# A change to a kernel

A Trainium2 kernel in Tile for eight cores. Each change is traced through the code before it is run; then its result is given, and at the end why.

## The inputs

From the reference program:

~~~python
D_MODEL = 1024
BATCH = 1
SEQ = 256
DEPTH = 2
N_EVEN = (DEPTH + 1) // 2
N_ODD = DEPTH // 2
N_Q_HEADS = 8
N_KV_HEADS = 2
HEAD_DIM = 64
Q_GROUP = N_Q_HEADS // N_KV_HEADS
WINDOW = 128
ATTN_BLOCK = 128
ALIBI_MAX = 8.0
CONV_WIDTH_B = D_MODEL // 2
CONV_GROUPS_B = 8
CONV_K_B = 3
Q_DIM = N_Q_HEADS * HEAD_DIM
KV_DIM = N_KV_HEADS * HEAD_DIM
EVEN_IN = Q_DIM + 2 * KV_DIM + 3 * CONV_WIDTH_B
EVEN_MIX = Q_DIM + CONV_WIDTH_B
EVEN_SPLITS = (Q_DIM, Q_DIM + KV_DIM, Q_DIM + 2 * KV_DIM, Q_DIM + 2 * KV_DIM + CONV_WIDTH_B, Q_DIM + 2 * KV_DIM + 2 * CONV_WIDTH_B)
LRU_WIDTH = D_MODEL
LRU_HEADS = 8
LRU_HEAD_DIM = LRU_WIDTH // LRU_HEADS
CONV_K_C = 4
LRU_C = 8.0
D_FF = (D_MODEL * 7) // 2
N_EXPERTS = 8
TOP_K = 2
MOE_BLOCK = 128
NORM_EPS = 1e-6
NEG_INF = -1e30
kernel_name = 'hybrid_swa_shortconv_rglru_moe'
~~~

## The kernel

This version passes the check below.

~~~python
import concourse.bass as bass
from concourse import mybir
ACT = mybir.ActivationFunctionType
ALU = mybir.AluOpType
AX = mybir.AxisListType
BF = mybir.dt.bfloat16
F32 = mybir.dt.float32
U32 = mybir.dt.uint32
C8 = ("core_a", "core_b", "hbm")
NEG = -1e30
CAP = 96
CAP2 = 256 - CAP
EPS = 1e-6
NMW = 54
CA = 768
N1, N2, N3, N4 = 10, 3, 11, 4
def input_shard_spec():
    return {
        "hy_conv_w": (None, None, C8),
        "hy_w_out": (None, None, C8),
        "rg_conv_w": (None, None, C8),
        "rg_conv_b": (None, C8),
        "rg_gate_a_w": (None, C8, None, None),
        "rg_gate_a_b": (None, C8),
        "rg_gate_x_w": (None, C8, None, None),
        "rg_gate_x_b": (None, C8),
        "rg_lambda": (None, C8),
        "rg_w_out": (None, None, C8),
        "ffn_w_gate": (None, None, C8),
        "ffn_w_up": (None, None, C8),
        "ffn_w_down": (None, C8, None),
        "moe_router": (None, C8, None),
        "moe_w_gate": (None, C8, None, None),
        "moe_w_up": (None, C8, None, None),
        "moe_w_down": (None, C8, None, None),
    }
def kernel(tc, ins, outs):
    nc = tc.nc
    pid = nc.partition_id()
    with (
        tc.tile_pool(name="const", bufs=1) as cp,
        tc.tile_pool(name="wts", bufs=1) as wp,
        tc.tile_pool(name="act", bufs=1) as ap,
        tc.tile_pool(name="tmp", bufs=2) as tp,
        tc.tile_pool(name="moew", bufs=NMW) as mp,
        tc.tile_pool(name="psa", bufs=7, space=bass.MemoryType.PSUM) as pp,
        tc.tile_pool(name="psb", bufs=1, space=bass.MemoryType.PSUM) as pq,
        tc.manual_schedule(),
    ):
        body(tc, nc, pid, ins, outs, cp, wp, ap, tp, mp, pp, pq)
def body(tc, nc, pid, ins, outs, cp, wp, ap, tp, mp, pp, pq):
    V, S, G, T = nc.vector, nc.scalar, nc.gpsimd, nc.tensor
    ld, ld2 = nc.sync, nc.scalar
    def bank(name="bank", shape=(128, 512)):
        return pp.tile(list(shape), F32, name=name, tag="bank")
    def after(dma, inst):
        tc.add_manual_dep(dma.ins, inst.ins.name, mybir.DependencyInfo(mybir.DependencyClass.Sync, mybir.DependencyReason.DATA), reason="stream")
    iop = cp.tile([128, 128], F32, name="iop")
    G.iota(iop[:], pattern=[[1, 128]], base=0, channel_multiplier=-1, allow_small_or_imprecise_dtypes=True)
    io8 = cp.tile([128, 8], F32, name="io8")
    G.iota(io8[:], pattern=[[1, 8]], base=0, channel_multiplier=0, allow_small_or_imprecise_dtypes=True)
    io96 = cp.tile([128, CAP], F32, name="io96")
    G.iota(io96[:], pattern=[[1, CAP]], base=0, channel_multiplier=0, allow_small_or_imprecise_dtypes=True)
    va = cp.tile([16, 128], BF, name="va")
    vb = cp.tile([64, 128], BF, name="vb")
    V.memset(vb[:], 0.0)
    ld2.dma_start(out=va[:], in_=ins["norm_mix"].rearrange("l (k p) -> (l k) p", p=128))
    x = ins["x"]
    xt = tp.tile([128, 2, 1024], BF, name="xt", tag="big", bufs=3)
    for t in range(2):
        ld.dma_start(out=xt[:, t], in_=x[0, t * 128:t * 128 + 128])
    w_in = ins["hy_w_in"]
    def mw(name, k, n):
        t = mp.tile([128, 1024], BF, name=name, tag="mw")
        return t[:, 0:k * n].rearrange("p (k n) -> p k n", k=k)
    wqk, wvv, wcb, wuu = mw("wqk", 8, 128), mw("wvv", 8, 64), mw("wcb", 8, 128), mw("wuu", 8, 64)
    kvo = (pid // 4) * 64
    w_src = w_in[0].rearrange("(k p) f -> p k f", p=128)
    for dst, off in ((wqk[:, :, 0:64], pid * 64), (wqk[:, :, 64:128], kvo + 512), (wvv, kvo + 640),
                     (wcb[:, :, 0:64], pid * 64 + 1280), (wcb[:, :, 64:128], pid * 64 + 768), (wuu, pid * 64 + 1792)):
        ld.dma_start(out=dst, in_=w_src[:, :, bass.ds(off, 64)])
    sk = cp.tile([128, 8], BF, name="sk")
    G.dma_start(out=sk[:], in_=ins["hy_sinks"][0:1, :].broadcast_to([128, 8]))
    G.dma_start(out=vb[16:17, 0:64], in_=ins["hy_q_gain"][:, :])
    G.dma_start(out=vb[16:17, 64:128], in_=ins["hy_k_gain"][:, :])
    G.dma_start(out=vb[17:20, 0:64], in_=ins["hy_conv_w"][0])
    G.dma_start(out=vb[8:9, :], in_=ins["norm_ffn"][0:1, bass.ds(pid * 128, 128)])
    G.dma_start(out=vb[9:10, :], in_=ins["norm_mix"][1:2, bass.ds(pid * 128, 128)])
    G.dma_start(out=vb[10:11, :], in_=ins["norm_ffn"][1:2, bass.ds(pid * 128, 128)])
    vc = cp.tile([16, 128], BF, name="vc")
    V.memset(vc[:], 0.0)
    G.dma_start(out=vc[8:16, :], in_=ins["norm_ffn"][1].rearrange("(k p) -> k p", p=128))
    G.dma_start(out=vc[0:4, :], in_=ins["rg_conv_w"][0])
    G.dma_start(out=vc[4:5, :], in_=ins["rg_conv_b"][:, :])
    G.dma_start(out=vc[5:6, :], in_=ins["rg_gate_a_b"][:, :])
    G.dma_start(out=vc[6:7, :], in_=ins["rg_gate_x_b"][:, :])
    G.dma_start(out=vc[7:8, :], in_=ins["rg_lambda"][:, :])
    xo = ap.tile([128, 2, 128], BF, name="xo")
    ld.dma_start(out=xo[:], in_=x[0].rearrange("(t p) d -> p t d", p=128)[:, :, bass.ds(pid * 128, 128)])
    wo = mw("wo", 8, 128)
    w_out = ins["hy_w_out"]
    ld.dma_start(out=wo[64:128], in_=w_out[0, 0:512].rearrange("(r p) d -> p r d", p=64))
    ld.dma_start(out=wo[0:64], in_=w_out[0, 512:1024].rearrange("(r p) d -> p r d", p=64))
    fgu = {(j, h): mw(f"fgu{j}{h}", 2, 448) for h in range(4) for j in range(2)}
    ftl = mw("ftl", 8, 128)
    fd = [mw(f"fd{i}", 1, 1024)[:, 0] for i in range(4)]
    wr = wp.tile([128, 8], BF, name="wr")
    rix, riy = mw("rix", 8, 128), mw("riy", 8, 128)
    gw = wp.tile([128, 2, 128], BF, name="gw")
    rout = mw("rout", 8, 128)
    r_src = ins["rg_w_in"][0].rearrange("(k p) f -> p k f", p=128)
    G.dma_start(out=wr[:], in_=ins["moe_router"][0])
    def load_ffn(j, h):
        return [ld.dma_start(out=fgu[(j, h)], in_=ins[("ffn_w_gate", "ffn_w_up")[j]][0][h * 256:(h + 1) * 256].rearrange("(k p) f -> p k f", p=128))]
    def load_fd():
        return [ld.dma_start(out=fd[0][0:64], in_=ins["ffn_w_down"][0][384:448])] + [
            ld.dma_start(out=fd[i], in_=ins["ffn_w_down"][0][i * 128 - 128:i * 128]) for i in (1, 2, 3)]
    def load_rg():
        return [
            ld.dma_start(out=rix, in_=r_src[:, :, bass.ds(pid * 128 + 1024, 128)]),
            ld.dma_start(out=riy, in_=r_src[:, :, bass.ds(pid * 128, 128)]),
        ]
    def load_rout():
        return [
            ld.dma_start(out=gw[:, 0, :], in_=ins["rg_gate_a_w"][0, 0]),
            ld.dma_start(out=gw[:, 1, :], in_=ins["rg_gate_x_w"][0, 0]),
            ld.dma_start(out=rout, in_=ins["rg_w_out"][0].rearrange("(r p) d -> p r d", p=128))]
    for h in range(4):
        load_ffn(0, h)
        load_ffn(1, h)
    mgu, mda, mdb = {}, {}, {}
    queue = [(kind, c, h) for c in range(14) for kind in "gu" for h in range(2)]
    queue += [("a", f, 0) for f in range(28)] + [("b", f, 0) for f in range(7)]
    wdn = ins["moe_w_down"][0, 0]
    def stream(n, inst):
        for _ in range(min(n, len(queue))):
            kind, c, h = queue.pop(0)
            t = mp.tile([128, 1024], BF, name=f"mw_{kind}{c}_{h}", tag="mw")
            if kind == "a":
                v = mda[c] = t[:, 0:CA]
                src = wdn[c * 128:(c + 1) * 128, 0:CA]
            elif kind == "b":
                v = mdb[c] = t[:].rearrange("p (k d) -> p k d", k=4)
                src = wdn[c * 512:(c + 1) * 512, CA:1024].rearrange("(k p) d -> p k d", p=128)
            else:
                v = mgu[(kind, c, h)] = t[:].rearrange("p (k f) -> p k f", k=4)
                src = ins["moe_w_gate" if kind == "g" else "moe_w_up"][0, 0][h * 512:h * 512 + 512, c * 256:(c + 1) * 256].rearrange("(k p) f -> p k f", p=128)
            d = ld.dma_start(out=v, in_=src)
            if inst is not None:
                after(d, inst)
    warm_t = cp.tile([128, 512], BF, name="warm_t")
    V.memset(warm_t[:], 0.0)
    warm_p = pq.tile([128, 512], F32, name="warm_p")
    def warm(n):
        i = None
        for _ in range(n):
            i = T.matmul(warm_p[:], warm_t[:, 0:128], warm_t[:], start=True, stop=True)
        return i
    epst = cp.tile([128, 1], F32, name="epst")
    V.memset(epst[:], EPS)
    scr = cp.tile([128, 2], F32, name="scr")
    V.memset(scr[:], 1.0)
    def preload(func, dep=None):
        S.activation(out=scr[:, 0:1], in_=scr[:, 1:2] if dep is None else dep, func=func, scale=0.0, bias=1.0)
    RS = ACT.Abs_reciprocal_sqrt
    preload(RS)
    warm(6)
    idf = cp.tile([128, 128], F32, name="idf")
    V.tensor_scalar(out=idf[:], in0=iop[:], scalar1=0.0, scalar2=None, op0=ALU.is_equal)
    idb = cp.tile([128, 128], BF, name="idb")
    V.tensor_copy(out=idb[:], in_=idf[:])
    ones = cp.tile([128, 128], BF, name="ones")
    V.memset(ones[:], 1.0)
    blk = cp.tile([128, 128], BF, name="blk")
    V.memset(blk[:], 0.0)
    V.memset(blk[0:64, 0:64], 1.0 / 64)
    V.memset(blk[64:128, 64:128], 1.0 / 64)
    sl8 = cp.tile([128, 8], F32, name="sl8")
    for h in range(8):
        V.memset(sl8[:, h:h + 1], -(2.0 ** -(h + 1)))
    nsl = cp.tile([128, 1], F32, name="nsl")
    V.tensor_copy(out=nsl[:], in_=sl8[:, bass.ds(pid, 1)])
    dif = tp.tile([128, 384], F32, name="dif", tag="dif", bufs=3)
    V.tensor_scalar(out=dif[:, 0:128], in0=iop[:], scalar1=-1.0, scalar2=None, op0=ALU.mult)
    V.tensor_scalar(out=dif[:, 128:256], in0=iop[:], scalar1=-1.0, scalar2=128.0, op0=ALU.mult, op1=ALU.add)
    inv = tp.tile([128, 384], F32, name="inv", tag="dif", bufs=3)
    V.tensor_scalar(out=inv[:, 0:128], in0=dif[:, 0:128], scalar1=0.0, scalar2=NEG, op0=ALU.is_lt, op1=ALU.mult)
    V.tensor_scalar(out=inv[:, 128:256], in0=dif[:, 128:256], scalar1=127.5, scalar2=NEG, op0=ALU.is_gt, op1=ALU.mult)
    bias = cp.tile([128, 384], BF, name="bias")
    V.scalar_tensor_tensor(out=bias[:, 0:256], in0=dif[:, 0:256], scalar=nsl[:], in1=inv[:, 0:256], op0=ALU.mult, op1=ALU.add)
    G.tensor_copy(out=bias[:, 256:384], in_=bias[:, 0:128])
    vps = bank("vps")
    T.matmul(vps[:, 0:16], va[:], idb[0:16, 0:16], start=True, stop=True)
    vT = cp.tile([128, 96], F32, name="vT")
    V.tensor_copy(out=vT[:, 0:16], in_=vps[:, 0:16])
    gmix0 = vT[:, 0:8]
    def ex(name, shape=(128, 8, 256), dt=BF):
        return ap.tile(list(shape), dt, name=name)
    bufa, bufb = ex("bufa"), ex("bufb")
    mixall, x1all, ffrcv, x2all, yall, x3all, mrcv = (bufa, bufb) * 3 + (bufa,)
    lgall = ex("lgall", (128, 8, 18), F32)
    ss1all = ex("ss1all", (128, 8, 2), F32)
    ss2all = ex("ss2all", (128, 8, 2), F32)
    finv = ex("finv", (128, 2, 1024))
    dests = [bufa, bufb, finv, lgall, ss1all, ss2all]
    with tc.collective(replica_groups=[list(range(8))], shared_outs=[d[:] for d in dests], sems=13) as cc:
        nsem = [0]
        def gather(dst, src, pat="R p f -> S p R f"):
            sem = cc.sems[nsem[0]]
            nsem[0] += 1
            inc = cc.remote_dma_broadcast_einops(dst, src, remote_sem=sem, repeat=pat)
            return lambda: cc.wait_inc(sem, inc, acquire=[dst])
        def a2a(dst, src):
            sem = cc.sems[nsem[0]]
            nsem[0] += 1
            inc = cc.remote_dma_broadcast_einops(dst, src, remote_sem=sem, rearrange="R p S f -> S p R f")
            return lambda: cc.wait_inc(sem, inc, acquire=[dst])
        def f32t(name, n=256, p=128):
            return tp.tile([p, n], F32, name=name, tag="f32t", bufs=10)
        def bcast_mm(dst, col):
            T.matmul(dst, col.broadcast_to([128, 128]), idf[:], start=True, stop=True)
        def ss_send(xT, dst, nm):
            sq = ap.tile([128, 256], BF, name="sq" + nm)
            S.activation(out=sq[:], in_=xT[:], func=ACT.Square, scale=1.0 / 32)
            ps = bank("ssp" + nm)
            warm(2)
            for t in range(2):
                T.matmul(ps[:, t:t + 1], sq[:, t * 128:t * 128 + 128], ones[:, 0:1], start=True, stop=True)
            ssl = ap.tile([128, 2], F32, name="ssl" + nm)
            si = V.tensor_copy(out=ssl[:], in_=ps[:, 0:2])
            return gather(dst[:], ssl[:]), si
        def ss_rstd(dst, nm):
            sst = ap.tile([128, 2], F32, name="sst" + nm)
            V.tensor_reduce(out=sst[:], in_=dst[:].rearrange("p r f -> p f r"), axis=AX.X, op=ALU.add)
            rs = ap.tile([128, 2], F32, name="rst" + nm)
            S.activation(out=rs[:], in_=sst[:], func=RS, bias=epst[:])
            return rs
        ss = ap.tile([128, 2], F32, name="ss")
        junk = tp.tile([128, 2, 1024], BF, name="junk", tag="big", bufs=3)
        for t in range(2):
            S.activation(out=junk[:, t], in_=xt[:, t], func=ACT.Square, scale=1.0 / 32, accum_out=ss[:, t:t + 1])
        rs0 = ap.tile([128, 2], F32, name="rs0")
        S.activation(out=rs0[:], in_=ss[:], func=RS, bias=epst[:])
        hT = tp.tile([128, 8, 256], BF, name="hT", tag="big", bufs=3)
        tps = [bank(f"tps{i}") for i in range(4)]
        for t in range(2):
            for k in range(8):
                o = (k % 2) * 256 + t * 128
                T.matmul(tps[k // 2][:, o:o + 128], xt[:, t, k * 128:(k + 1) * 128], idb[:], start=True, stop=True)
        def hT_v(k, n):
            V.tensor_tensor(out=hT[:, k:k + n], in0=tps[k // 2][:, (k % 2) * 256:(k % 2) * 256 + n * 256].rearrange("p (a b) -> p a b", a=n),
                            in1=gmix0[:, k:k + n].unsqueeze(2).broadcast_to([128, n, 256]), op=ALU.mult)
        def hT_s(k):
            S.activation(out=hT[:, k], in_=tps[k // 2][:, (k % 2) * 256:(k % 2) * 256 + 256], func=ACT.Copy, scale=gmix0[:, k:k + 1])
        hT_v(0, 2)
        hT_s(6)
        hT_v(2, 2)
        hT_s(7)
        hT_s(5)
        hT_v(4, 1)
        e1 = ap.tile([128, 2], F32, name="e1")
        V.tensor_scalar(out=e1[:], in0=ss[:], scalar1=EPS, scalar2=EPS, op0=ALU.add, op1=ALU.mult)
        rb = bank("rb0")
        for t in range(2):
            bcast_mm(rb[:, t * 128:t * 128 + 128], rs0[:, t:t + 1])
        qk = bank("qkps")
        for i, k in enumerate((0, 1, 6, 7, 2, 3, 5, 4)):
            T.matmul(qk[:, 0:256], wqk[:, k], hT[:, k], start=i == 0, stop=i == 7)
        sqk = ap.tile([128, 256], BF, name="sqk")
        S.activation(out=sqk[:], in_=qk[:, 0:256], func=ACT.Square)
        mqk = bank("mqk")
        for t in range(2):
            T.matmul(mqk[:, t * 128:t * 128 + 128], e1[:, t:t + 1].broadcast_to([128, 128]), idf[:], start=t == 0, stop=False, skip_group_check=True)
        T.matmul(mqk[:, 0:256], blk[:], sqk[:], start=False, stop=True, skip_group_check=True)
        vbp = bank("vbp")
        T.matmul(vbp[:, 0:64], vb[:], idb[0:64, 0:64], start=True, stop=True)
        vps2 = bank("vvps")
        for t in range(2):
            for k in range(8):
                T.matmul(vps2[:, t * 64:t * 64 + 64], hT[:, k, t * 128:t * 128 + 128], wvv[:, k], start=k == 0, stop=k == 7)
        rbc = ap.tile([64, 256], F32, name="rbc")
        V.tensor_copy(out=rbc[:], in_=rb[0:64, 0:256])
        V.tensor_copy(out=vT[:, 16:80], in_=vbp[:, 0:64])
        gf0, gm1, gf1o = vT[:, 24:25], vT[:, 25:26], vT[:, 26:27]
        qkg = vT[:, 32:33]
        V.tensor_scalar(out=vT[0:64, 32:33], in0=vT[0:64, 32:33], scalar1=0.125, scalar2=None, op0=ALU.mult)
        rbc2 = ap.tile([64, 256], F32, name="rbc2")
        G.tensor_tensor(out=rbc2[:], in0=rbc[:], in1=rbc[:], op=ALU.mult)
        rqk = f32t("rqk", 256, 128)
        S.activation(out=rqk[:], in_=mqk[:, 0:256], func=RS)
        preload(ACT.Exp, rqk[:, 0:1])
        vv = ap.tile([128, 2, 64], BF, name="vv")
        for t in range(2):
            S.activation(out=vv[:, t], in_=vps2[:, t * 64:t * 64 + 64], func=ACT.Copy, scale=rs0[:, t:t + 1])
        qT = ap.tile([64, 256], BF, name="qT")
        kT = ap.tile([64, 256], BF, name="kT")
        V.scalar_tensor_tensor(out=qT[:], in0=qk[0:64, 0:256], scalar=qkg[0:64], in1=rqk[0:64], op0=ALU.mult, op1=ALU.mult)
        V.scalar_tensor_tensor(out=kT[:], in0=qk[64:128, 0:256], scalar=qkg[64:128], in1=rqk[64:128], op0=ALU.mult, op1=ALU.mult)
        cb = bank("cbps")
        for k in range(8):
            T.matmul(cb[:, 0:256], wcb[:, k], hT[:, k], start=k == 0, stop=k == 7)
        sc = bank("scps")
        T.matmul(sc[:, 0:128], idb[:], bias[:, 0:128], start=True, stop=False)
        T.matmul(sc[:, 0:128], qT[:, 0:128], kT[:, 0:128], start=False, stop=True)
        T.matmul(sc[:, 128:384], idb[:], bias[:, 128:384], start=True, stop=False)
        T.matmul(sc[:, 128:384], qT[:, 128:256], kT[:, 0:256], start=False, stop=True)
        cu_ = bank("cups")
        for k in range(8):
            T.matmul(cu_[0:64, 0:256], wuu[:, k], hT[:, k], start=k == 0, stop=k == 7)
        warm(4)
        sink = cp.tile([128, 1], F32, name="sink")
        V.tensor_copy(out=sink[:], in_=sk[:, bass.ds(pid, 1)])
        nm = ap.tile([128, 2], F32, name="nm")
        V.reduce_max(out=nm[:, 0:1], in_=sc[:, 0:128], axis=AX.X)
        V.reduce_max(out=nm[:, 1:2], in_=sc[:, 128:384], axis=AX.X)
        V.tensor_scalar(out=nm[:], in0=nm[:], scalar1=sink[:], scalar2=-1.0, op0=ALU.max, op1=ALU.mult)
        gb = f32t("gb", 256, 64)
        V.tensor_tensor(out=gb[:], in0=cb[64:128, 0:256], in1=rbc[:], op=ALU.mult)
        p = ap.tile([128, 384], BF, name="p")
        den = ap.tile([128, 2], F32, name="den")
        es = ap.tile([128, 2], F32, name="es")
        S.activation(out=p[:, 0:128], in_=sc[:, 0:128], func=ACT.Exp, bias=nm[:, 0:1], accum_out=den[:, 0:1])
        S.activation(out=p[:, 128:384], in_=sc[:, 128:384], func=ACT.Exp, bias=nm[:, 1:2], accum_out=den[:, 1:2])
        S.activation(out=es[:], in_=nm[:], func=ACT.Exp, bias=sink[:])
        cw = ap.tile([64, 3, 64], BF, name="cw")
        for j in range(3):
            V.tensor_scalar(out=cw[:, j], in0=idf[0:64, 0:64], scalar1=vT[0:64, 33 + j:34 + j], scalar2=None, op0=ALU.mult)
        uT = f32t("uT", 256, 64)
        V.tensor_tensor(out=uT[:], in0=cu_[0:64, 0:256], in1=rbc2[:], op=ALU.mult)
        pt = bank("ptps")
        T.matmul(pt[:, 0:128], p[:, 0:128], idb[:], start=True, stop=True)
        T.matmul(pt[:, 128:256], p[:, 128:256], idb[:], start=True, stop=True)
        T.matmul(pt[:, 256:384], p[:, 256:384], idb[:], start=True, stop=True)
        V.tensor_tensor(out=den[:], in0=den[:], in1=es[:], op=ALU.add)
        V.reciprocal(out=den[:], in_=den[:])
        pts = ap.tile([128, 384], BF, name="pts")
        V.tensor_copy(out=pts[:, 0:192], in_=pt[:, 0:192])
        S.copy(out=pts[:, 192:384], in_=pt[:, 192:384])
        rdp = bank("rdp")
        for t in range(2):
            bcast_mm(rdp[:, t * 128:t * 128 + 128], den[:, t:t + 1])
        rdb = ap.tile([128, 256], F32, name="rdb")
        S.copy(out=rdb[64:128], in_=rdp[64:128, 0:256])
        cu = ap.tile([64, 258], BF, name="cu")
        V.memset(cu[:, 0:2], 0.0)
        V.tensor_tensor(out=cu[:, 2:258], in0=cb[0:64, 0:256], in1=uT[:], op=ALU.mult)
        ov = bank("ovps")
        T.matmul(ov[64:128, 0:128], vv[:, 0], pts[:, 0:128], start=True, stop=True)
        T.matmul(ov[64:128, 128:256], vv[:, 0], pts[:, 128:256], start=True, stop=False)
        T.matmul(ov[64:128, 128:256], vv[:, 1], pts[:, 256:384], start=False, stop=True)
        cvp0 = bank("cvp0")
        for j in range(3):
            T.matmul(cvp0[0:64, 0:256], cw[:, j], cu[:, j:j + 256], start=j == 0, stop=j == 2)
        mix = ap.tile([128, 256], BF, name="mix")
        V.tensor_tensor(out=mix[64:128], in0=ov[64:128, 0:256], in1=rdb[64:128], op=ALU.mult)
        mixi = V.tensor_tensor(out=mix[0:64], in0=cvp0[0:64, 0:256], in1=gb[:], op=ALU.mult)
        w = gather(mixall[:], mix[:])
        for d in load_fd():
            after(d, mixi)
        psx = bank("x0ps")
        for t in range(2):
            T.matmul(psx[:, t * 128:t * 128 + 128], xo[:, t], idb[:], start=True, stop=True)
        T.matmul(psx[:, 256:272], vc[:], idb[0:16, 0:16], start=True, stop=True)
        x0T = ap.tile([128, 256], F32, name="x0T")
        V.tensor_copy(out=x0T[:], in_=psx[:, 0:256])
        x0g = ap.tile([128, 256], F32, name="x0g")
        V.tensor_scalar(out=x0g[:], in0=x0T[:], scalar1=gf0, scalar2=None, op0=ALU.mult)
        V.tensor_copy(out=vT[:, 80:96], in_=psx[:, 256:272])
        gffn1 = vT[:, 88:96]
        lam = vT[:, 87:88]
        sp = cp.tile([128, 4], F32, name="sp")
        V.tensor_scalar(out=sp[:, 0:1], in0=lam, scalar1=-1.0, scalar2=None, op0=ALU.mult)
        V.tensor_tensor(out=sp[:, 1:2], in0=sp[:, 0:1], in1=lam, op=ALU.max)
        S.activation(out=sp[:, 1:2], in_=sp[:, 1:2], func=ACT.Exp, scale=-1.0)
        S.activation(out=sp[:, 1:2], in_=sp[:, 1:2], func=ACT.Ln, bias=1.0)
        preload(RS)
        wrf = cp.tile([128, 8], F32, name="wrf")
        V.tensor_copy(out=wrf[:], in_=wr[:])
        mye = cp.tile([128, 1], F32, name="mye")
        V.tensor_copy(out=mye[:], in_=io8[:, bass.ds(pid, 1)])
        warm(8)
        w()
        ps = bank("wops")
        for r in range(8):
            T.matmul(ps[:, 0:256], wo[:, r], mixall[:, r], start=r == 0, stop=r == 7)
        x1b = ap.tile([128, 256], BF, name="x1b")
        xi = V.scalar_tensor_tensor(out=x1b[:], in0=ps[:, 0:256], scalar=gf0, in1=x0g[:], op0=ALU.mult, op1=ALU.add)
        x1T = ap.tile([128, 256], F32, name="x1T")
        V.tensor_tensor(out=x1T[:], in0=ps[:, 0:256], in1=x0T[:], op=ALU.add)
        w = gather(x1all[:], x1b[:])
        ws, si = ss_send(x1T, ss1all, "1")
        for d in load_rg() + load_rout():
            after(d, si)
        stream(N1, si)
        V.tensor_scalar(out=sp[:, 0:1], in0=sp[:, 0:1], scalar1=0.0, scalar2=None, op0=ALU.max)
        V.tensor_tensor(out=sp[:, 0:1], in0=sp[:, 0:1], in1=sp[:, 1:2], op=ALU.add)
        V.tensor_scalar(out=sp[:, 2:3], in0=sp[:, 0:1], scalar1=-4.0, scalar2=None, op0=ALU.mult)
        V.tensor_scalar(out=sp[:, 3:4], in0=sp[:, 0:1], scalar1=4.0, scalar2=None, op0=ALU.mult)
        hb = cp.tile([128, 2], F32, name="hb")
        V.tensor_scalar(out=hb[:], in0=vT[:, 85:87], scalar1=0.5, scalar2=None, op0=ALU.mult)
        cbias = vT[:, 84:85]
        for h in range(4):
            for j in range(2):
                G.tensor_copy(out=ftl[:, h * 2:h * 2 + 2, j * 64:j * 64 + 64], in_=fgu[(j, h)][:, :, 384:448])
        warm(2)
        w()
        hid = ap.tile([128, 4, 256], BF, name="hid")
        G.memset(hid[64:128, 0], 0.0)
        G.memset(fd[0][64:128], 0.0)
        gus = [bank(f"gu{ft}") for ft in range(4)]
        rb1 = f32t("rb1")
        def gu_mm(ft):
            if ft == 0:
                for k in range(8):
                    T.matmul(gus[0][:, 0:256], ftl[:, k], x1all[:, k], start=k == 0, stop=k == 7)
                return
            for j in range(2):
                for k in range(8):
                    T.matmul(gus[ft][:, j * 256:j * 256 + 256], fgu[(j, k // 2)][:, k % 2, (ft - 1) * 128:ft * 128], x1all[:, k], start=k == 0, stop=k == 7)
        def gu_ev(ft):
            gu = gus[ft]
            n = 64 if ft == 0 else 128
            gs = tp.tile([128, 2, 256], F32, name="gs")
            V.tensor_tensor(out=gs[0:n, 0], in0=gu[0:n, 0:256], in1=rb1[0:n], op=ALU.mult)
            usrc = gu[64:128, 0:256] if ft == 0 else gu[:, 256:512]
            V.tensor_tensor(out=gs[0:n, 1], in0=usrc, in1=rb1[64:128] if ft == 0 else rb1[:], op=ALU.mult)
            sg = tp.tile([128, 256], F32, name="sg")
            S.activation(out=sg[0:n], in_=gs[0:n, 0], func=ACT.Silu)
            V.tensor_tensor(out=hid[0:n, ft], in0=sg[0:n], in1=gs[0:n, 1], op=ALU.mult)
        gu_mm(0)
        ws()
        rs1 = ss_rstd(ss1all, "1")
        preload(ACT.Silu, rs1[:, 0:1])
        rbp = bank("rb1p")
        for t in range(2):
            bcast_mm(rbp[:, t * 128:t * 128 + 128], rs1[:, t:t + 1])
        V.tensor_copy(out=rb1[:], in_=rbp[:, 0:256])
        for ft in range(4):
            if ft > 0:
                gu_mm(ft)
            gu_ev(ft)
        ffp = tp.tile([128, 8, 256], BF, name="ffp", tag="big", bufs=3)
        dps = {}
        def fd_mm(r, fts):
            if r not in dps:
                dps[r] = bank(f"fdps{r}")
            for ft in fts:
                T.matmul(dps[r][:, 0:256], fd[ft][:, r * 128:r * 128 + 128], hid[:, ft], start=ft == 0, stop=ft == 3)
        def fd_ev(r):
            if r % 2 == 0:
                return V.tensor_copy(out=ffp[:, r], in_=dps[r][:, 0:256])
            return S.copy(out=ffp[:, r], in_=dps[r][:, 0:256])
        for r in range(4):
            fd_mm(r, (0, 1, 2))
        for r in range(8):
            fd_mm(r, (3,) if r < 4 else (0, 1, 2, 3))
            ffi = fd_ev(r)
        preload(RS, ffp[:, 7, 0:1])
        w = a2a(ffrcv[:], ffp[:])
        stream(N2, ffi)
        x1g = ap.tile([128, 256], F32, name="x1g")
        V.tensor_scalar(out=x1g[:], in0=x1T[:], scalar1=gm1, scalar2=None, op0=ALU.mult)
        tri = cp.tile([128, 128], BF, name="tri")
        V.tensor_scalar(out=tri[:], in0=iop[:], scalar1=0.0, scalar2=None, op0=ALU.is_gt)
        dcv = cp.tile([128, 4, 128], BF, name="dcv")
        for j in range(4):
            V.tensor_scalar(out=dcv[:, j], in0=idf[:], scalar1=vT[:, 80 + j:81 + j], scalar2=None, op0=ALU.mult)
        warm(4)
        w()
        ps = bank("x2ps")
        for r in range(8):
            T.matmul(ps[:, 0:256], idb[:], ffrcv[:, r], start=r == 0, stop=r == 7)
        x2b = ap.tile([128, 256], BF, name="x2b")
        xi = V.scalar_tensor_tensor(out=x2b[:], in0=ps[:, 0:256], scalar=gm1, in1=x1g[:], op0=ALU.mult, op1=ALU.add)
        x2T = ap.tile([128, 256], F32, name="x2T")
        V.tensor_tensor(out=x2T[:], in0=ps[:, 0:256], in1=x1T[:], op=ALU.add)
        w = gather(x2all[:], x2b[:])
        ws, si = ss_send(x2T, ss2all, "2")
        stream(N3, si)
        x2g = ap.tile([128, 256], F32, name="x2g")
        V.tensor_scalar(out=x2g[:], in0=x2T[:], scalar1=gf1o, scalar2=None, op0=ALU.mult)
        ps = bank("x2o")
        for t in range(2):
            T.matmul(ps[:, t * 128:t * 128 + 128], x2T[:, t * 128:t * 128 + 128], idf[:], start=True, stop=True)
        x2o = ap.tile([128, 256], F32, name="x2o")
        V.tensor_copy(out=x2o[:], in_=ps[:, 0:256])
        xp = ap.tile([128, 259], BF, name="xp")
        V.memset(xp[:, 0:3], 0.0)
        warm(2)
        w()
        yx = bank("yxps")
        for k in range(8):
            T.matmul(yx[:, 256:512], rix[:, k], x2all[:, k], start=k == 0, stop=k == 7)
        ws()
        rs2 = ss_rstd(ss2all, "2")
        preload(ACT.Exp, rs2[:, 0:1])
        rbp = bank("rb2p")
        for t in range(2):
            bcast_mm(rbp[:, t * 128:t * 128 + 128], rs2[:, t:t + 1])
        yx2 = bank("yxps2")
        for k in range(8):
            T.matmul(yx2[:, 0:256], riy[:, k], x2all[:, k], start=k == 0, stop=k == 7)
        rb2 = f32t("rb2")
        S.copy(out=rb2[:], in_=rbp[:, 0:256])
        V.tensor_tensor(out=xp[:, 3:259], in0=yx[:, 256:512], in1=rb2[:], op=ALU.mult)
        yb = f32t("yb")
        V.tensor_tensor(out=yb[:], in0=yx2[:, 0:256], in1=rb2[:], op=ALU.mult)
        cvp = bank("cvp")
        for j in range(4):
            T.matmul(cvp[:, 0:256], dcv[:, j], xp[:, j:j + 256], start=j == 0, stop=j == 3)
        xcb = ap.tile([128, 256], BF, name="xcb")
        S.activation(out=xcb[:], in_=cvp[:, 0:256], func=ACT.Identity, bias=cbias)
        ri = bank("rips")
        T.matmul(ri[:, 0:256], gw[:, 0], xcb[:], start=True, stop=True)
        T.matmul(ri[:, 256:512], gw[:, 1], xcb[:], start=True, stop=True)
        warm(26)
        xc = f32t("xc")
        yq = f32t("yq")
        V.tensor_tensor(out=yq[:], in0=yb[:], in1=yb[:], op=ALU.mult)
        V.tensor_scalar(out=yq[:], in0=yq[:], scalar1=0.7978845608028654 * 0.044715, scalar2=0.7978845608028654, op0=ALU.mult, op1=ALU.add)
        V.tensor_tensor(out=yq[:], in0=yq[:], in1=yb[:], op=ALU.mult)
        V.tensor_scalar(out=xc[:], in0=cvp[:, 0:256], scalar1=cbias, scalar2=0.5, op0=ALU.add, op1=ALU.mult)
        S.activation(out=yq[:], in_=yq[:], func=ACT.Tanh)
        tr = ap.tile([128, 2, 256], F32, name="tr")
        S.activation(out=tr[:, 0], in_=ri[:, 0:256], func=ACT.Tanh, scale=0.5, bias=hb[:, 0:1])
        a = f32t("a", 256, 128)
        S.activation(out=a[:], in_=tr[:, 0], func=ACT.Exp, scale=sp[:, 2:3], bias=sp[:, 2:3])
        th = f32t("th")
        S.activation(out=th[:], in_=tr[:, 0], func=ACT.Tanh, scale=sp[:, 3:4], bias=sp[:, 3:4])
        S.activation(out=tr[:, 1], in_=ri[:, 256:512], func=ACT.Tanh, scale=0.5, bias=hb[:, 1:2])
        m2 = f32t("m2", 256, 128)
        V.tensor_tensor(out=m2[:], in0=a[:], in1=a[:], op=ALU.mult)
        V.scalar_tensor_tensor(out=m2[:], in0=m2[:], scalar=1.0, in1=th[:], op0=ALU.add, op1=ALU.mult)
        preload(ACT.Sqrt, tr[:, 1, 0:1])
        S.activation(out=m2[:], in_=m2[:], func=ACT.Sqrt)
        ix = f32t("ix", 256, 128)
        V.scalar_tensor_tensor(out=ix[:], in0=tr[:, 1], scalar=1.0, in1=xc[:], op0=ALU.add, op1=ALU.mult)
        V.tensor_scalar(out=yq[:], in0=yq[:], scalar1=0.5, scalar2=0.5, op0=ALU.mult, op1=ALU.add)
        V.tensor_tensor(out=yb[:], in0=yq[:], in1=yb[:], op=ALU.mult)
        V.memset(m2[:, 0:1], 1.0)
        V.tensor_tensor(out=m2[:], in0=m2[:], in1=ix[:], op=ALU.mult)
        hs = f32t("hs", 256, 128)
        V.tensor_tensor_scan(out=hs[:], data0=a[:], data1=m2[:], initial=0.0, op0=ALU.mult, op1=ALU.add)
        yh = ap.tile([128, 256], BF, name="yh")
        yi = V.tensor_tensor(out=yh[:], in0=hs[:], in1=yb[:], op=ALU.mult)
        w = gather(yall[:], yh[:])
        stream(N4, yi)
        preload(RS, m2[:, 0:1])
        warm(6)
        w()
        pT = bank("x3ps")
        for r in range(8):
            T.matmul(pT[:, 0:256], rout[:, r], yall[:, r], start=r == 0, stop=r == 7)
        x3g = f32t("x3g")
        V.scalar_tensor_tensor(out=x3g[:], in0=pT[:, 0:256], scalar=gf1o, in1=x2g[:], op0=ALU.mult, op1=ALU.add)
        x3T = f32t("x3T")
        V.tensor_tensor(out=x3T[:], in0=pT[:, 0:256], in1=x2T[:], op=ALU.add)
        sq3 = ap.tile([128, 256], BF, name="sq3")
        S.activation(out=sq3[:], in_=x3T[:], func=ACT.Square, scale=1.0 / 32)
        pK = bank("x3pk")
        lg = bank("lgps")
        def pk_mm(t):
            for r in range(8):
                T.matmul(pK[:, t * 128:t * 128 + 128], yall[:, r, t * 128:t * 128 + 128], rout[:, r], start=r == 0, stop=r == 7)
        pk_mm(0)
        for t in range(2):
            T.matmul(lg[:, t * 8:t * 8 + 8], x3g[:, t * 128:t * 128 + 128], wrf[:], start=True, stop=True)
        for t in range(2):
            T.matmul(lg[:, 16 + t:17 + t], sq3[:, t * 128:t * 128 + 128], ones[:, 0:1], start=True, stop=True)
        lgs = ap.tile([128, 18], F32, name="lgs")
        S.copy(out=lgs[:], in_=lg[:, 0:18])
        pk_mm(1)
        x3b = ap.tile([128, 2, 128], BF, name="x3b")
        x3i = V.tensor_tensor(out=x3b[:].rearrange("p t d -> p (t d)"), in0=pK[:, 0:256], in1=x2o[:], op=ALU.add)
        wl = gather(lgall[:], lgs[:])
        x3v = x3all[:].rearrange("p r f -> p (r f)").rearrange("p (t d) -> p t d", t=2)
        w3 = gather(x3v, x3b[:], "R p t d -> S p t (R d)")
        stream(91 - (N1 + N2 + N3 + N4), warm(4))
        warm(4)
        wl()
        lgt = ap.tile([128, 18], F32, name="lgt")
        V.tensor_reduce(out=lgt[:], in_=lgall[:].rearrange("p r f -> p f r"), axis=AX.X, op=ALU.add)
        rs3 = ap.tile([128, 2], F32, name="rs3")
        S.activation(out=rs3[:], in_=lgt[:, 16:18], func=RS, bias=epst[:])
        preload(ACT.Silu, rs3[:, 0:1])
        mx = ap.tile([128, 2, 8], F32, name="mx")
        mi = ap.tile([128, 2, 8], U32, name="mi")
        for t in range(2):
            V.max(out=mx[:, t], in_=lgt[:, t * 8:t * 8 + 8])
            V.max_index(out=mi[:, t], in_max=mx[:, t], in_values=lgt[:, t * 8:t * 8 + 8])
        mif = ap.tile([128, 2, 2], F32, name="mif")
        V.tensor_copy(out=mif[:], in_=mi[:, :, 0:2])
        eq = ap.tile([128, 2, 2], F32, name="eq")
        V.tensor_scalar(out=eq[:], in0=mif[:], scalar1=mye[:], scalar2=None, op0=ALU.is_equal)
        mk = ap.tile([128, 2], BF, name="mk")
        V.tensor_tensor(out=mk[:], in0=eq[:, :, 0], in1=eq[:, :, 1], op=ALU.add)
        ppos = bank("ppos")
        T.matmul(ppos[:, 0:1], tri[:], mk[:, 0:1], start=True, stop=True)
        T.matmul(ppos[:, 1:2], tri[:], mk[:, 1:2], start=True, stop=False)
        T.matmul(ppos[:, 1:2], ones[:], mk[:, 0:1], start=False, stop=True)
        for t in range(2):
            T.matmul(ppos[:, 2:3], ones[:], mk[:, t:t + 1], start=t == 0, stop=t == 1)
        mkr = ap.tile([128, 2], F32, name="mkr")
        V.tensor_tensor(out=mkr[:], in0=mk[:], in1=rs3[:], op=ALU.mult)
        pos = ap.tile([128, 2], F32, name="pos")
        V.tensor_copy(out=pos[:], in_=ppos[:, 0:2])
        pg = ap.tile([128, 2, CAP], BF, name="pg")
        for t in range(2):
            V.tensor_scalar(out=pg[:, t], in0=io96[:], scalar1=pos[:, t:t + 1], scalar2=mkr[:, t:t + 1], op0=ALU.is_equal, op1=ALU.mult)
        w3()
        xe = ap.tile([128, 8, CAP], BF, name="xe")
        for h in range(2):
            ps = bank("xeps")
            for rr in range(4):
                r = h * 4 + rr
                for t in range(2):
                    T.matmul(ps[:, rr * CAP:(rr + 1) * CAP], x3v[:, t, r * 128:r * 128 + 128], pg[:, t], start=t == 0, stop=t == 1)
            V.tensor_tensor(out=xe[:, h * 4:h * 4 + 4], in0=ps[:, 0:4 * CAP].rearrange("p (r c) -> p r c", r=4),
                            in1=gffn1[:, h * 4:h * 4 + 4].unsqueeze(2).broadcast_to([128, 4, CAP]), op=ALU.mult)
        gate = ap.tile([128, 2], F32, name="gate")
        pos_t = ap.tile([CAP, 256], BF, name="pos_t")
        cnt_i = ap.tile([128, 1], U32, name="cnt_i")
        mkf = ap.tile([128, 2], F32, name="mkf")
        ext = ap.tile([128, 2, 1024], BF, name="ext")
        G.memset(ext[:], 0.0)
        def gates():
            dl = ap.tile([128, 2], F32, name="dl")
            V.tensor_tensor(out=dl[:], in0=mx[:, :, 0], in1=mx[:, :, 1], op=ALU.subtract)
            V.tensor_tensor(out=dl[:], in0=dl[:], in1=rs3[:], op=ALU.mult)
            S.activation(out=dl[:], in_=dl[:], func=ACT.Tanh, scale=0.5)
            g12 = ap.tile([128, 2, 2], F32, name="g12")
            V.tensor_scalar(out=g12[:, :, 0], in0=dl[:], scalar1=0.5, scalar2=0.5, op0=ALU.mult, op1=ALU.add)
            V.tensor_scalar(out=g12[:, :, 1], in0=dl[:], scalar1=-0.5, scalar2=0.5, op0=ALU.mult, op1=ALU.add)
            V.tensor_tensor(out=g12[:], in0=g12[:], in1=eq[:], op=ALU.mult)
            V.tensor_tensor(out=gate[:], in0=g12[:, :, 0], in1=g12[:, :, 1], op=ALU.add)
            V.tensor_copy(out=mkf[:], in_=mk[:])
            po = ap.tile([128, 2, CAP], BF, name="po")
            for t in range(2):
                V.tensor_scalar(out=po[:, t], in0=io96[:], scalar1=pos[:, t:t + 1], scalar2=mkf[:, t:t + 1], op0=ALU.is_equal, op1=ALU.mult)
            pst = bank("pst")
            for t in range(2):
                T.matmul(pst[0:CAP, t * 128:t * 128 + 128], po[:, t], idb[:], start=True, stop=True)
            V.tensor_copy(out=pos_t[:], in_=pst[0:CAP, 0:256])
            V.tensor_copy(out=cnt_i[:], in_=ppos[:, 2:3])
            return nc.values_load(cnt_i[0:1, 0:1])
        mh = ap.tile([128, 28, CAP], BF, name="mh")
        for c in range(14):
            if c == 1:
                cnt = gates()
            gu = bank("mgu")
            for j in range(2):
                for kind, o in (("g", j * 2 * CAP), ("u", (j * 2 + 1) * CAP)):
                    for k in range(8):
                        T.matmul(gu[:, o:o + CAP], mgu[(kind, c, k // 4)][:, k % 4, j * 128:j * 128 + 128], xe[:, k], start=k == 0, stop=k == 7)
            guv = gu[:, 0:4 * CAP].rearrange("p (j w c) -> p j w c", j=2, w=2)
            sg = tp.tile([128, 2, CAP], F32, name="msg")
            S.activation(out=sg[:], in_=guv[:, :, 0], func=ACT.Silu)
            V.tensor_tensor(out=mh[:, c * 2:c * 2 + 2], in0=sg[:], in1=guv[:, :, 1], op=ALU.mult)
        def overflow():
            def slot(name, k, n):
                return mp.tile([128, 1024], BF, name=name, tag="mw")[:, 0:k * n].rearrange("p (k n) -> p k n", k=k)
            H2 = CAP2 // 2
            wgt = [slot(f"ow{i}", 4, 256) for i in range(8)]
            mh2 = [slot(f"omh{i}", 6, CAP2) for i in range(5)]
            xe2 = [slot(f"oxe{i}", 4, CAP2) for i in range(2)]
            ye2 = [slot(f"oye{i}", 1, 1024) for i in range(2)]
            oh, oht = slot("ooh", 4, CAP2), slot("ooht", 2, 256)
            io2 = f32t("io2")
            G.iota(io2[:, 0:CAP2], pattern=[[1, CAP2]], base=CAP, channel_multiplier=0, allow_small_or_imprecise_dtypes=True)
            for t in range(2):
                V.tensor_scalar(out=oh[:, t], in0=io2[:, 0:CAP2], scalar1=pos[:, t:t + 1], scalar2=mkr[:, t:t + 1], op0=ALU.is_equal, op1=ALU.mult)
                V.tensor_scalar(out=oh[:, 2 + t], in0=io2[:, 0:CAP2], scalar1=pos[:, t:t + 1], scalar2=mkf[:, t:t + 1], op0=ALU.is_equal, op1=ALU.mult)
            for g in range(2):
                ps = bank("opt")
                for t in range(2):
                    T.matmul(ps[0:H2, t * 128:t * 128 + 128], oh[:, 2 + t, g * H2:g * H2 + H2], idb[:], start=True, stop=True)
                V.tensor_copy(out=oht[0:H2, g], in_=ps[0:H2, 0:256])
            for r in range(8):
                ps = bank("oxp")
                for t in range(2):
                    T.matmul(ps[:, 0:CAP2], x3v[:, t, r * 128:r * 128 + 128], oh[:, t], start=t == 0, stop=t == 1)
                V.tensor_scalar(out=xe2[r // 4][:, r % 4], in0=ps[:, 0:CAP2], scalar1=gffn1[:, r:r + 1], scalar2=None, op0=ALU.mult)
            for c in range(14):
                wt = wgt[c % 2 * 4:c % 2 * 4 + 4]
                for i, nm in enumerate(("moe_w_gate", "moe_w_up")):
                    for h in range(2):
                        ld.dma_start(out=wt[i * 2 + h], in_=ins[nm][0, 0][h * 512:h * 512 + 512, c * 256:(c + 1) * 256].rearrange("(k p) f -> p k f", p=128))
                for j in range(2):
                    ps = bank("ogu")
                    for i in range(2):
                        for k in range(8):
                            T.matmul(ps[:, i * CAP2:i * CAP2 + CAP2], wt[i * 2 + k // 4][:, k % 4, j * 128:j * 128 + 128], xe2[k // 4][:, k % 4], start=k == 0, stop=k == 7)
                    so = f32t("oso")
                    S.activation(out=so[:, 0:CAP2], in_=ps[:, 0:CAP2], func=ACT.Silu)
                    f = c * 2 + j
                    V.tensor_tensor(out=mh2[f // 6][:, f % 6], in0=so[:, 0:CAP2], in1=ps[:, CAP2:2 * CAP2], op=ALU.mult)
            yo2 = [bank(f"oyo{i}") for i in range(4)]
            for f in range(28):
                wd = wgt[f % 8].rearrange("p k n -> p (k n)")
                ld.dma_start(out=wd, in_=wdn[f * 128:(f + 1) * 128])
                for g in range(2):
                    for d in range(2):
                        T.matmul(yo2[g * 2 + d][0:H2], mh2[f // 6][:, f % 6, g * H2:g * H2 + H2], wd[:, d * 512:d * 512 + 512], start=f == 0, stop=f == 27)
            for g in range(2):
                for d in range(2):
                    V.tensor_copy(out=ye2[g][0:H2, 0, d * 512:d * 512 + 512], in_=yo2[g * 2 + d][0:H2])
            for t in range(2):
                for d in range(2):
                    ps = bank("oyt")
                    for g in range(2):
                        T.matmul(ps[:], oht[0:H2, g, t * 128:t * 128 + 128], ye2[g][0:H2, 0, d * 512:d * 512 + 512], start=g == 0, stop=g == 1)
                    V.tensor_copy(out=ext[:, t, d * 512:d * 512 + 512], in_=ps[:])
        with tc.If(cnt > CAP):
            overflow()
        fv = finv[:]
        pieces = {}
        def evac(nm, n, srcs):
            ye = ap.tile([CAP, n], BF, name="ye" + nm)
            o = 0
            for i, (src, m) in enumerate(srcs):
                if i % 2 == 0:
                    V.tensor_copy(out=ye[:, o:o + m], in_=src)
                else:
                    S.copy(out=ye[:, o:o + m], in_=src)
                o += m
            return ye
        def scatter(nm, n, off, ye):
            part = ap.tile([128, 8, 2, n // 8], BF, name="part" + nm)
            pv = part[:]
            q = n // 8
            for t in range(2):
                for i, (o, m) in enumerate([(o, min(384, n - o)) for o in range(0, n, 384)]):
                    ps = bank("yt")
                    T.matmul(ps[:, 0:m], idb[:], ext[:, t, off + o:off + o + m], start=True, stop=False)
                    T.matmul(ps[:, 0:m], pos_t[:, t * 128:t * 128 + 128], ye[:, o:o + m], start=False, stop=True)
                    dst = pv[:, o // q:(o + m) // q, t]
                    src = ps[:, 0:m].rearrange("p (r d) -> p r d", d=q)
                    if (t if n < 384 else i) == 0:
                        pi = V.tensor_scalar(out=dst, in0=src, scalar1=gate[:, t:t + 1], scalar2=None, op0=ALU.mult)
                    else:
                        pi = S.activation(out=dst, in_=src, func=ACT.Copy, scale=gate[:, t:t + 1])
            return part, pi
        def send(n, part, o):
            mr = mrcv[:].rearrange("p r f -> p (r f)")[:, o:o + 2 * n].rearrange("p (r f) -> p r f", r=8)
            return mr, a2a(mr, part[:].rearrange("p s t d -> p s (t d)"))
        def finish(nm, n, o, mr):
            q = n // 8
            ps = bank("fin")
            for r in range(8):
                T.matmul(ps[:, 0:2 * q], idb[:], mr[:, r], start=r == 0, stop=r == 7)
            fin = ap.tile([128, 2, q], BF, name="fin" + nm)
            V.tensor_tensor(out=fin[:], in0=ps[:, 0:2 * q].rearrange("p (t d) -> p t d", t=2), in1=x3v[:, :, bass.ds(pid * q + o, q)], op=ALU.add)
            return gather(fv[:, :, o:o + n], fin[:], "R p t d -> S p t (R d)")
        def store(o, n):
            nc.sync.dma_start(out=outs[0][0].rearrange("(t p) d -> p t d", p=128)[:, :, o:o + n], in_=fv[:, :, o:o + n])
        CB = 1024 - CA
        ya0, ya1 = bank("ya0"), bank("ya1")
        for f in range(28):
            T.matmul(ya0[0:CAP], mh[:, f], mda[f][:, 0:512], start=f == 0, stop=f == 27)
            T.matmul(ya1[0:CAP, 0:CA - 512], mh[:, f], mda[f][:, 512:CA], start=f == 0, stop=f == 27)
        yb_ = bank("yb")
        def down_b(fs):
            for f in fs:
                T.matmul(yb_[0:CAP, 0:CB], mh[:, f], mdb[f // 4][:, f % 4], start=f == 0, stop=f == 27)
        yea = evac("a", CA, [(ya0[0:CAP], 512), (ya1[0:CAP, 0:CA - 512], CA - 512)])
        down_b(range(0, 4))
        pa, pi = scatter("a", CA, 0, yea)
        mra, wa = send(CA, pa, 0)
        down_b(range(4, 12))
        wa()
        wfa = finish("a", CA, 0, mra)
        down_b(range(12, 28))
        yeb = evac("b", CB, [(yb_[0:CAP, 0:CB], CB)])
        pb, pi = scatter("b", CB, CA, yeb)
        mrb, wb = send(CB, pb, 2 * CA)
        wfa()
        store(0, CA)
        wb()
        wfb = finish("b", CB, CA, mrb)
        wfb()
        store(CA, CB)
~~~

## The check

Each version is built for the chip and then run in the instruction-level simulator with its race detector on. The run must end, and the outputs must be finite and agree with the reference within bounds. A version can fail by a data race, a semaphore race, a deadlock, NaN or inf, wrong values, a read of memory that it has not written, or a refusal by the build. The simulator fills memory that was never written with NaN and refuses most reads of bytes that still belong to an earlier tile. Tile gives a tile its slot at its first write; tiles of one tag take their slots in the order in which the code first writes them, while other ready work may be reordered; a deadlock over slots is found when the kernel is built.

## Change 1, to the kernel above

~~~diff
--- before.py
+++ after.py
@@ -8,10 +8,10 @@
 U32 = mybir.dt.uint32
 C8 = ("core_a", "core_b", "hbm")
 NEG = -1e30
-CAP = 96
+CAP = 64
 CAP2 = 256 - CAP
 EPS = 1e-6
-NMW = 54
+NMW = 55
 CA = 768
 N1, N2, N3, N4 = 10, 3, 11, 4
 def input_shard_spec():
@@ -660,8 +660,9 @@
             def slot(name, k, n):
                 return mp.tile([128, 1024], BF, name=name, tag="mw")[:, 0:k * n].rearrange("p (k n) -> p k n", k=k)
             H2 = CAP2 // 2
-            wgt = [slot(f"ow{i}", 4, 256) for i in range(8)]
-            mh2 = [slot(f"omh{i}", 6, CAP2) for i in range(5)]
+            wt = [slot(f"ow{i}", 4, 256) for i in range(4)]
+            wd = [slot(f"owd{i}", 1, 1024) for i in range(2)]
+            mh2 = slot("omh", 2, CAP2)
             xe2 = [slot(f"oxe{i}", 4, CAP2) for i in range(2)]
             ye2 = [slot(f"oye{i}", 1, 1024) for i in range(2)]
             oh, oht = slot("ooh", 4, CAP2), slot("ooht", 2, 256)
@@ -680,27 +681,29 @@
                 for t in range(2):
                     T.matmul(ps[:, 0:CAP2], x3v[:, t, r * 128:r * 128 + 128], oh[:, t], start=t == 0, stop=t == 1)
                 V.tensor_scalar(out=xe2[r // 4][:, r % 4], in0=ps[:, 0:CAP2], scalar1=gffn1[:, r:r + 1], scalar2=None, op0=ALU.mult)
-            for c in range(14):
-                wt = wgt[c % 2 * 4:c % 2 * 4 + 4]
+            yo2 = [bank(f"oyo{i}") for i in range(4)]
+            for i in range(4):
+                T.matmul(yo2[i][0:H2], warm_t[:, 0:H2], warm_t[:], start=True, stop=False)
+            pg2 = [bank(f"ogu{j}") for j in range(2)]
+            with tc.For_i(0, 14) as c:
                 for i, nm in enumerate(("moe_w_gate", "moe_w_up")):
                     for h in range(2):
-                        ld.dma_start(out=wt[i * 2 + h], in_=ins[nm][0, 0][h * 512:h * 512 + 512, c * 256:(c + 1) * 256].rearrange("(k p) f -> p k f", p=128))
+                        ld.dma_start(out=wt[i * 2 + h], in_=ins[nm][0, 0][h * 512:h * 512 + 512, bass.ds(c * 256, 256)].rearrange("(k p) f -> p k f", p=128))
                 for j in range(2):
-                    ps = bank("ogu")
+                    ld.dma_start(out=wd[j][:, 0], in_=wdn[bass.ds(c * 256 + j * 128, 128)])
+                for j in range(2):
                     for i in range(2):
                         for k in range(8):
-                            T.matmul(ps[:, i * CAP2:i * CAP2 + CAP2], wt[i * 2 + k // 4][:, k % 4, j * 128:j * 128 + 128], xe2[k // 4][:, k % 4], start=k == 0, stop=k == 7)
+                            T.matmul(pg2[j][:, i * CAP2:i * CAP2 + CAP2], wt[i * 2 + k // 4][:, k % 4, j * 128:j * 128 + 128], xe2[k // 4][:, k % 4], start=k == 0, stop=k == 7)
                     so = f32t("oso")
-                    S.activation(out=so[:, 0:CAP2], in_=ps[:, 0:CAP2], func=ACT.Silu)
-                    f = c * 2 + j
-                    V.tensor_tensor(out=mh2[f // 6][:, f % 6], in0=so[:, 0:CAP2], in1=ps[:, CAP2:2 * CAP2], op=ALU.mult)
-            yo2 = [bank(f"oyo{i}") for i in range(4)]
-            for f in range(28):
-                wd = wgt[f % 8].rearrange("p k n -> p (k n)")
-                ld.dma_start(out=wd, in_=wdn[f * 128:(f + 1) * 128])
-                for g in range(2):
-                    for d in range(2):
-                        T.matmul(yo2[g * 2 + d][0:H2], mh2[f // 6][:, f % 6, g * H2:g * H2 + H2], wd[:, d * 512:d * 512 + 512], start=f == 0, stop=f == 27)
+                    S.activation(out=so[:, 0:CAP2], in_=pg2[j][:, 0:CAP2], func=ACT.Silu)
+                    V.tensor_tensor(out=mh2[:, j], in0=so[:, 0:CAP2], in1=pg2[j][:, CAP2:2 * CAP2], op=ALU.mult)
+                for j in range(2):
+                    for g in range(2):
+                        for d in range(2):
+                            T.matmul(yo2[g * 2 + d][0:H2], mh2[:, j, g * H2:g * H2 + H2], wd[j][:, 0, d * 512:d * 512 + 512], start=False, stop=False)
+            for i in range(4):
+                T.matmul(yo2[i][0:H2], warm_t[:, 0:H2], warm_t[:], start=False, stop=True)
             for g in range(2):
                 for d in range(2):
                     V.tensor_copy(out=ye2[g][0:H2, 0, d * 512:d * 512 + 512], in_=yo2[g * 2 + d][0:H2])
~~~

### Trace

1. The hunks, in order.
 - `CAP = 64` makes `CAP2` 192 and touches `io96`, `pg`, `po`, `xe`, `mh`, `msg`, `pos_t`, `ye*`, and the `mgu` and `xeps` banks. `NMW = 55` gives tag `mw` one more slot.
 - In `overflow()`, `wgt` (8) and five `omh` become `wt` (4), `wd` (2) and one `mh2`.
 - `yo2` moves up and is opened by a zero matmul with `start=True`. Two `pg2` banks replace the rotating `ogu`.
 - The unrolled 14 and 28 trips become one `tc.For_i(0, 14)` with dynamic DMA sources. The down product is fused into the trip, and a zero matmul with `stop=True` closes `yo2`.

2. Shapes under `CAP = 64`.
 - `xeps` uses 4*64 = 256 fp32 columns of 512. `mgu` uses 4*64 = 256, and its `(j w c)` view has 2*2*64 = 256.
 - `pst[0:CAP, ...]` is 64 partitions. `ya0[0:CAP]` and `yb_[0:CAP, 0:CB]` are 64 partitions, and `ye` is `[64, n]`.
 - In `scatter`, the `pos_t` matmul contracts 64 rows on both operands, after an `idb` matmul that contracts 128. Both write the same 128 x m output, so the group covers one region.
 All starts are partition 0 and each output stays in one 2 KiB bank.

3. Shapes under `CAP2 = 192`, `H2 = 96`.
 - A slot holds 1024 bf16. `oh` and `oxe` need 4*192 = 768, `oht` 512, `omh` 2*192 = 384, `wt` 4*256 = 1024, `owd` 1024 and `oye` 1024.
 - `ogu` needs 2*192 = 384 fp32 of 512. `io2[:, 0:192]` and `so[:, 0:192]` fit the 256-wide `f32t`.
 - `yo2[i][0:H2]` is 96 x 512 fp32, one full bank.
 The iota has `base=CAP`, so positions 64 to 255 are covered. `pg` and `po` cover 0 to 63. Every routed token is in exactly one set.

4. Is the overflow path now entered? There are 256 tokens with two choices each, so 512 assignments over eight experts, a mean of 64. Unless the routing is exactly balanced, some core has `cnt > CAP`. The path therefore has to be right, not merely buildable.

5. SBUF growth. `NMW` adds 2048 bytes per partition. Savings: `mh` 28*32*2 = 1792, `xe` 8*32*2 = 512, `msg` 2*32*4 = 256 in each of two buffers, `io96` 128, `pg` 128, `po` 128. The sum is 3200, more than 2048, so usage falls.

6. Slots of `mw`. Before the stream: 4 + 1 + 8 + 1 + 4 + 2 + 1 = 21 tiles. The stream has 56 + 28 + 7 = 91, and `N1+N2+N3+N4` = 28 with 63 later gives all 91. At the `If`, the 56 gate/up tiles have had their last read in the 14 trips above, and 28 + 7 = 35 down tiles are live. The old overflow took 8 + 5 + 2 + 2 + 2 = 19, total 54, which explains the old constant. The new one takes 4 + 2 + 1 + 2 + 2 + 2 = 13, total 48 of 55. No slot cycle arises, even if all 13 live to the end of the block.

7. PSUM slots: seven in `psa`. `ppos` is last read in `gates()` by `V.tensor_copy(out=cnt_i[:], in_=ppos[:, 2:3])`, and `mgu` banks end at their multiply. `opt` and `oxp` rotate and end before the loop. Live in the loop: `yo2` 4 + `pg2` 2 = 6. The pool `psb` keeps its own bank, for `warm_p`. `oyt` comes after `pg2` is finished, with `yo2` either live or released; at least three slots remain. It closes without a wait cycle.

8. Question: is `yo2` accumulated properly over a runtime loop?
 - Opening: `T.matmul(yo2[i][0:H2], warm_t[:, 0:H2], warm_t[:], start=True, stop=False)`. `warm_t` was zeroed by `V.memset(warm_t[:], 0.0)`, so 0 is written over 96 x 512 and the bits are set there.
 - Trip 0 adds f = 0 and 1, trip 7 adds f = 14 and 15, trip 13 adds f = 26 and 27, all with `start=False`.
 - The closing matmul adds zero.
 The Trainium skill's PSUM page says a first matmul clears bits only in its own bank and written quadrants, and later ones add where the bit is set. The `start=True` matmuls of `pg2` in each trip hit other banks, since live tiles never share one. The sum survives all 14 trips.

9. Inside `pg2[j]`, the i = 0 group over columns 0:192 ends at k = 7 before the i = 1 group opens on 192:384. The second opening clears bits, not data, so the gate half stays readable. `S.activation(... in_=pg2[j][:, 0:CAP2])` and the `V.tensor_tensor` then read a finished bank. Only one of the multiply's inputs is in PSUM (`so` is SBUF), as the PSUM page demands.

10. Indices of the dynamic loads. Gate/up columns are `c * 256` to `c * 256 + 255`: 0..255, 1792..2047, 3328..3583, and `D_FF` is 3584. Down rows `c * 256 + j * 128`: 0, 128 at c = 0; 3328, 3456 at c = 13, ending at 3584. Gate column block j of trip c is f = 2c + j, the same f as `wd[j]` and `mh2[:, j]`. Destination `wd[j][:, 0]` is [128, 1024], matching the 128 rows of `wdn`.

11. Could the next trip's DMA overwrite `wt`, or the next matmul overwrite `pg2`, while still being read? Only one set of buffers is used, so nothing inside a trip separates them. The default back edge of `For_i` is a drain, an all-engine barrier, semaphore reset and another barrier. Every read of `wt`, `wd`, `mh2` and `pg2` precedes it on its engine, and each DMA of the trip has been waited on by the matmuls that consume it. The overwrite is ordered.

12. Could the barrier hang, since the loop sits in `tc.If(cnt > CAP)`? The barrier is among the engines of one core, and `cnt` comes from one `values_load` with one value, so all engines of a core take the same branch. Cores that skip the branch do not take part. Remote traffic from such cores meanwhile is the `send` into `mrcv`, which is `bufa`; overflow reads `x3v`, which is `bufb`. `yall` in `bufa` was last read before `x3b` was sent. How the builder nests the loop's semaphore resets in an `If` is not shown, and is the remaining uncertainty.

13. First writers of everything read. `oht` rows 0:96 and `ye2` rows 0:96 are written and read at the same extent. `mh2` columns 0:384 are written by j = 0, 1 before the down matmuls. `wt` and `wd` are filled whole each trip. `xe2` is filled for r = 0..7 before the loop. `ext` is zeroed by `G.memset` and overwritten whole on the branch. No unwritten read appears.

14. Values: the down sum adds the same 28 terms in the same order in fp32, with bf16 `mh2` as earlier. `ext` enters `scatter` before the gate scale, as do the first 64 positions. Results should agree with the reference.

15. Weighing: slots, banks, bounds and accumulation all close. The riskiest access is the single-buffered reload of `wt` across trips, closed by the full barrier of `with tc.For_i(0, 14) as c:`. What remains is the unseen handling of a loop nested in the `If`. The forecast is a pass.

Verdict before the run: it passes the check (chance of passing: 70 in 100).

### Result

The version passed the check.

## Why change 1 passed

A near version deadlocked:

~~~text
concourse.bass_interp.DeadlockException: Deadlock detected!
Tile ooh_1640 (needed by I-1621, BassTileConditionalBlock from kernel.py::714) is waiting for a slot of tag 'mw' of pool 'moew' (bufs=54); only 35 of that tag's slots are held (by mw_a0_0_958, mw_a10_0_978, mw_a11_0_980, mw_a12_0_982, mw_a13_0_984, mw_a14_0_986, mw_a15_0_988, mw_a16_0_990, mw_a17_0_992, mw_a18_0_994, mw_a19_0_996, mw_a1_0_960, mw_a20_0_998, mw_a21_0_1000, mw_a22_0_1002, mw_a23_0_1004, mw_a24_0_1006, mw_a25_0_1008, mw_a26_0_1010, mw_a27_0_1012, mw_a2_0_962, mw_a3_0_964, mw_a4_0_966, mw_a5_0_968, mw_a6_0_970, mw_a7_0_972, mw_a8_0_974, mw_a9_0_976, mw_b0_0_1014, mw_b1_0_1016, mw_ [cut]
[cut]
~~~

From that version to this one:

~~~diff
--- before.py
+++ after.py
@@ -12,5 +12,5 @@
 CAP2 = 256 - CAP
 EPS = 1e-6
-NMW = 54
+NMW = 55
 CA = 768
 N1, N2, N3, N4 = 10, 3, 11, 4
@@ -661,7 +661,7 @@
                 return mp.tile([128, 1024], BF, name=name, tag="mw")[:, 0:k * n].rearrange("p (k n) -> p k n", k=k)
             H2 = CAP2 // 2
-            wgt = [slot(f"ow{i}", 4, 256) for i in range(8)]
-            MF = 1024 // CAP2
-            mh2 = [slot(f"omh{i}", MF, CAP2) for i in range(-(-28 // MF))]
+            wt = [slot(f"ow{i}", 4, 256) for i in range(4)]
+            wd = [slot(f"owd{i}", 1, 1024) for i in range(2)]
+            mh2 = slot("omh", 2, CAP2)
             xe2 = [slot(f"oxe{i}", 4, CAP2) for i in range(2)]
             ye2 = [slot(f"oye{i}", 1, 1024) for i in range(2)]
@@ -682,25 +682,27 @@
                     T.matmul(ps[:, 0:CAP2], x3v[:, t, r * 128:r * 128 + 128], oh[:, t], start=t == 0, stop=t == 1)
                 V.tensor_scalar(out=xe2[r // 4][:, r % 4], in0=ps[:, 0:CAP2], scalar1=gffn1[:, r:r + 1], scalar2=None, op0=ALU.mult)
-            for c in range(14):
-                wt = wgt[c % 2 * 4:c % 2 * 4 + 4]
+            yo2 = [bank(f"oyo{i}") for i in range(4)]
+            for i in range(4):
+                T.matmul(yo2[i][0:H2], warm_t[:, 0:H2], warm_t[:], start=True, stop=False)
+            pg2 = [bank(f"ogu{j}") for j in range(2)]
+            with tc.For_i(0, 14) as c:
                 for i, nm in enumerate(("moe_w_gate", "moe_w_up")):
                     for h in range(2):
-                        ld.dma_start(out=wt[i * 2 + h], in_=ins[nm][0, 0][h * 512:h * 512 + 512, c * 256:(c + 1) * 256].rearrange("(k p) f -> p k f", p=128))
+                        ld.dma_start(out=wt[i * 2 + h], in_=ins[nm][0, 0][h * 512:h * 512 + 512, bass.ds(c * 256, 256)].rearrange("(k p) f -> p k f", p=128))
                 for j in range(2):
-                    ps = bank("ogu")
+                    ld.dma_start(out=wd[j][:, 0], in_=wdn[bass.ds(c * 256 + j * 128, 128)])
+                for j in range(2):
                     for i in range(2):
                         for k in range(8):
-                            T.matmul(ps[:, i * CAP2:i * CAP2 + CAP2], wt[i * 2 + k // 4][:, k % 4, j * 128:j * 128 + 128], xe2[k // 4][:, k % 4], start=k == 0, stop=k == 7)
+                            T.matmul(pg2[j][:, i * CAP2:i * CAP2 + CAP2], wt[i * 2 + k // 4][:, k % 4, j * 128:j * 128 + 128], xe2[k // 4][:, k % 4], start=k == 0, stop=k == 7)
                     so = f32t("oso")
-                    S.activation(out=so[:, 0:CAP2], in_=ps[:, 0:CAP2], func=ACT.Silu)
-                    f = c * 2 + j
-                    V.tensor_tensor(out=mh2[f // MF][:, f % MF], in0=so[:, 0:CAP2], in1=ps[:, CAP2:2 * CAP2], op=ALU.mult)
-            yo2 = [bank(f"oyo{i}") for i in range(4)]
-            for f in range(28):
-                wd = wgt[f % 8].rearrange("p k n -> p (k n)")
-                ld.dma_start(out=wd, in_=wdn[f * 128:(f + 1) * 128])
-                for g in range(2):
-                    for d in range(2):
-                        T.matmul(yo2[g * 2 + d][0:H2], mh2[f // MF][:, f % MF, g * H2:g * H2 + H2], wd[:, d * 512:d * 512 + 512], start=f == 0, stop=f == 27)
+                    S.activation(out=so[:, 0:CAP2], in_=pg2[j][:, 0:CAP2], func=ACT.Silu)
+                    V.tensor_tensor(out=mh2[:, j], in0=so[:, 0:CAP2], in1=pg2[j][:, CAP2:2 * CAP2], op=ALU.mult)
+                for j in range(2):
+                    for g in range(2):
+                        for d in range(2):
+                            T.matmul(yo2[g * 2 + d][0:H2], mh2[:, j, g * H2:g * H2 + H2], wd[j][:, 0, d * 512:d * 512 + 512], start=False, stop=False)
+            for i in range(4):
+                T.matmul(yo2[i][0:H2], warm_t[:, 0:H2], warm_t[:], start=False, stop=True)
             for g in range(2):
                 for d in range(2):
~~~

The easiest place to break was tag `mw` at the `If`. The tiles of the 28 `a` and 7 `b` loads are read only after the block, so 28 + 7 = 35 slots stay held; the near version's message counts the same 35.

The rule comes from the message and the language: the conditional block is scheduled as one unit, and a tile it needs waits for a slot of its tag.

The near version had `NMW = 54`, so 19 slots were free. With `CAP2` 192, `MF = 1024 // CAP2` is 5 and `mh2` took 6 tiles. The block therefore wanted 8 + 6 + 2 + 2 + 2 = 20, one too many. The 35 tiles are read by code after the block, so no slot could come free; the message names `ooh`.

Here `mh2 = slot("omh", 2, CAP2)` is one tile, with 4 `wt` and 2 `wd`: 4 + 2 + 1 + 2 + 2 + 2 = 13, and 35 + 13 = 48 of 55. The loop hunk makes one `mh2` enough, because each trip consumes its two f blocks at once into `yo2`. 48 also fits 54, and 55 alone would cover the near version's need; neither combination was run.

The kernel before the change took 19 slots, exactly 54.

The trace in hindsight. The forecast was right. Step 6 decided it: 35 held plus 13 is 48 of 55, and 19 for the old block made 54; both recount. Its 21 earlier tiles and 91 streamed tiles also recount, as do step 5's 3200 bytes saved against 2048 added and step 7's six banks of seven. Step 12 left the nesting of the loop in the `If` as a doubt; the pass settles that the build accepts it and the simulator finds no hang, not what a chip does. Step 4's reasoning that some core overflows unless routing is exactly balanced holds, but the pass does not print which cores took the branch.

To carry over. When a capacity constant changes the tile count of a conditional block, then for a tag like `mw` here, with at least as many slots as the block has tiles, add every slot the block wants to the slots held by other tiles that are still used after it, and compare with `bufs`.
